# Two-stage transformer forward pass with convolution, latent and compressed attention

A Trainium2 kernel in Tile, and a series of changes to it. Each change is traced through the code, then its result is given.

The kernel keeps 512 tokens of width 1024 as eight `x` tiles in SBUF and runs normalisation, convolution, attention and feed-forward blocks over them in unrolled loops. Weight blocks and most activations are split from fp32 into a high and a low float32r part, and `mm` adds three TensorE products per block into a PSUM bank; ScalarE and VectorE empty the banks, and GpSimd takes part of the SBUF arithmetic. In `mlp`, most of the first weight matrix is multiplied by a Strassen-like scheme: `pair_sums` prepares activation sums, `pair_units` prepares weight sums, and `fast_pair` combines their products while `fill` interleaves the second matrix. Tiles come from pools in which tiles of one tag share a fixed number of slots, and PSUM is divided anew by `psum_phase`. Dependencies between tiles, and the release of a slot after its last reader, order the engines.

## The inputs

The reference program's inputs, by name, type and shape:

~~~text
x: float32 [1, 512, 1024]
p: float32 [1, 1, 512, 256]
positions: int32 [1, 512]
g_mix_pre: float32 [1, 1024]
w_in: float32 [1, 1024, 1696]
g_q_a: float32 [1, 384]
w_q_b: float32 [1, 384, 768]
g_kv_a: float32 [1, 256]
w_kv_b: float32 [1, 256, 1024]
conv_w: float32 [1, 31, 512]
conv_b: float32 [1, 512]
conv_ln_g: float32 [1, 512]
conv_ln_b: float32 [1, 512]
w_o: float32 [1, 1024, 1024]
g_mix_post: float32 [1, 1024]
g_ffn_pre: float32 [1, 1024]
w_ffn_gate: float32 [1, 1024, 2816]
w_ffn_up: float32 [1, 1024, 2816]
ffn_dw_w: float32 [1, 3, 2816]
ffn_dw_b: float32 [1, 2816]
w_ffn_down: float32 [1, 2816, 1024]
g_ffn_post: float32 [1, 1024]
w_ple_proj: float32 [1, 256, 1024]
g_ple: float32 [1, 1024]
w_ple_gate: float32 [1, 1024, 1024]
rel_bias_2: float32 [32, 16]
norm_mix_2: float32 [2, 1024]
norm_mlp_2: float32 [2, 1024]
mlp_w1_2: float32 [2, 1024, 4096]
mlp_w2_2: float32 [2, 4096, 1024]
a_w_in_2: float32 [1, 1024, 3072]
a_conv_w_2: float32 [1, 3, 1024]
a_w_out_2: float32 [1, 1024, 1024]
kv_norm_2: float32 [1024]
w_kv_2: float32 [1024, 1536]
cmp_pe_k_2: float32 [32, 64]
cmp_pe_v_2: float32 [32, 64]
phi_k_w1_2: float32 [2048, 256]
phi_k_w2_2: float32 [256, 64]
phi_v_w1_2: float32 [2048, 256]
phi_v_w2_2: float32 [256, 64]
b_w_qg_2: float32 [1, 1024, 1072]
b_w_o_2: float32 [1, 1024, 1024]
final_norm_2: float32 [1024]
~~~

## The kernel

This version passes the check below. Parts that the changes do not touch are left out, as marked.

~~~python
import math
import numpy as np
import concourse.bass as bass
from concourse import mybir
FT = mybir.dt.float32
FR = mybir.dt.float32r
I32 = mybir.dt.int32
OP = mybir.AluOpType
AF = mybir.ActivationFunctionType
PSUM = bass.MemoryType.PSUM
T = 512
D = 1024
KT = D // 128
MH = 8
NH = 16
DFF1 = 2816
FT1 = DFF1 // 128
DFF2 = 4096
EPS = 1e-6
BIG = 1.0e30
CW = 31
ALL = slice(0, T)
HALVES = (slice(0, T // 2), slice(T // 2, T))
CHUNKS = ((0, 3), (3, 5), (5, 7), (7, 8))
_NEXT = [[("q", 0), ("q", 1)], [("k",)], [("v",)], []]
def _with_out(c):
    return [*_NEXT[:2], _NEXT[2] + [("p", c, 0, 4)], _NEXT[3] + [("p", c, 4, 8)]]
TASKS = [*_NEXT, *_with_out(0), *_with_out(1), [], [], [("p", 2, 0, 2)], [("p", 2, 2, 8)]]
PLACE = (2, 0, 0, 0) * 3 + (0, 0, 0, 0)
SPREAD = (0, 0, 8, 16, 24, 30, 30, 30, 30)
_COLS = [("g_mix_pre", 8), ("g_q_a", 3), ("g_kv_a", 2), ("conv_w", 4 * CW), ("conv_b", 4),
# ... lines 32 to 41 left out
NCOL = _n
def _vec(v):
    return np.asarray(v).reshape(-1, 128).T
def _units(w):
    w = np.asarray(w)
    k, m = w.shape
    return np.ascontiguousarray(
        w.reshape(k // 128, 128, m // 128, 128).transpose(2, 1, 0, 3).reshape(m // 128, 128, k))
def _unit(w):
    w = np.asarray(w)
    k, m = w.shape
    return np.ascontiguousarray(w.reshape(k // 128, 128, m).transpose(1, 0, 2).reshape(128, -1))
# ... lines 54 to 71 left out
def _pack(I):
    f = np.float32
    A = {}
    A["x"] = np.ascontiguousarray(I["x"][0].T.reshape(KT, 128, T))
    A["p"] = np.ascontiguousarray(I["p"][0, 0].T.reshape(2, 128, T))
    A["pos"] = np.ascontiguousarray(np.asarray(I["positions"]).reshape(1, T))
    A["ident"] = np.eye(128, dtype=f)
    rep = np.zeros((64, 128), f)
    for c in range(128):
        rep[c % 32, c] = 1.0
        rep[32 + c % 32, c] = 1.0
    A["rep"] = rep
    q = np.arange(128)[:, None]
    k = np.arange(T)[None, :]
# ... lines 86 to 90 left out
    A["maskc"] = np.ascontiguousarray(
        np.where(okc, 0.0, BIG).astype(f).transpose(2, 3, 1, 0).reshape(128, 512))
    anyc = np.ones((128, 16), f)
    anyc[:31, :4] = 0.0
    A["anyc"] = anyc
    cols = {
        "g_mix_pre": _vec(I["g_mix_pre"][0]), "g_q_a": _vec(I["g_q_a"][0]),
        "g_kv_a": _vec(I["g_kv_a"][0]),
        "conv_w": np.asarray(I["conv_w"][0]).reshape(CW, 4, 128).transpose(2, 1, 0).reshape(128, -1),
        "conv_b": _vec(I["conv_b"][0]), "conv_ln_g": _vec(I["conv_ln_g"][0]),
        "conv_ln_b": _vec(I["conv_ln_b"][0]), "g_mix_post": _vec(I["g_mix_post"][0]),
        "g_ffn_pre": _vec(I["g_ffn_pre"][0]),
        "ffn_dw_w": np.asarray(I["ffn_dw_w"][0]).reshape(3, FT1, 128).transpose(2, 1, 0).reshape(128, -1),
        "ffn_dw_b": _vec(I["ffn_dw_b"][0]), "g_ffn_post": _vec(I["g_ffn_post"][0]),
        "g_ple": _vec(I["g_ple"][0]),
        "norm_mix0": _vec(I["norm_mix_2"][0]), "norm_mlp0": _vec(I["norm_mlp_2"][0]),
        "norm_mlp1": _vec(I["norm_mlp_2"][1]),
        "a_conv_w": np.asarray(I["a_conv_w_2"][0]).reshape(3, 8, 128).transpose(2, 1, 0).reshape(128, -1),
        "kv_norm": _vec(I["kv_norm_2"]), "norm_mix1": _vec(I["norm_mix_2"][1]),
        "final_norm": _vec(I["final_norm_2"]),
        "pe_k": np.asarray(I["cmp_pe_k_2"]).reshape(16, 128).T,
        "pe_v": np.asarray(I["cmp_pe_v_2"]).reshape(16, 128).T,
        "rope": _rope_consts(),
    }
    A["cols"] = np.ascontiguousarray(np.concatenate([np.asarray(cols[c]) for c, _ in _COLS], 1).astype(f))
    w = np.asarray(I["w_in"][0])
    parts = []
    for c in range(4):
# ... lines 119 to 123 left out
    A["w_kr"] = _unit(np.concatenate([kr, kr[:, swap]], 1))
    w = np.asarray(I["w_q_b"][0]).reshape(384, MH, 96)
    parts = []
    for h in range(MH):
        nope, rope = w[:, h, :64], w[:, h, 64:]
        parts += [nope, rope, rope[:, swap]] if h % 2 == 0 else [rope, rope[:, swap], nope]
    A["w_q_b"] = _units(np.concatenate(parts, 1))
    w = np.asarray(I["w_kv_b"][0]).reshape(256, MH, 128)
    A["w_kb"] = _unit(w[:, :, :64].reshape(256, 512))
    A["w_vb"] = _unit(w[:, :, 64:].reshape(256, 512))
    A["w_o"] = _units(I["w_o"][0])
    g, u = np.asarray(I["w_ffn_gate"][0]), np.asarray(I["w_ffn_up"][0])
    A["w_gate"] = _units(g)
    A["w_up"] = _units(u)
    w = np.asarray(I["w_ffn_down"][0])
    A["w_down0"] = _units(w[:1024])
    A["w_down1"] = _units(w[1024:2048])
# ... lines 141 to 145 left out
    for l in range(2):
        A[f"mlp1_{l}"] = _units(I["mlp_w1_2"][l])[:4]
        A[f"mlp1f_{l}"] = _blocks(I["mlp_w1_2"][l])
        w = np.asarray(I["mlp_w2_2"][l])
        for c in range(8):
            A[f"mlp2_{l}_{c}"] = _units(w[c * 512:(c + 1) * 512])
    w = np.asarray(I["w_kv_2"]).reshape(D, 6, 4, 64)
    A["w_raw"] = _units(np.concatenate([w[:, 0].reshape(D, 256), w[:, 1].reshape(D, 256)], 1))
    A["w_k"] = _units(np.concatenate([w[:, 2 + 2 * b, g_] for g_ in range(4) for b in range(2)], 1))
    A["w_v"] = _units(np.concatenate([w[:, 3 + 2 * b, g_] for g_ in range(4) for b in range(2)], 1))
    w = np.asarray(I["b_w_qg_2"][0])
    A["w_q"] = _units(w[:, :1024])
    A["w_g"] = _unit(w[:, 1024:])
    w = np.asarray(I["b_w_o_2"][0])
    for c, (a, b) in enumerate(CHUNKS[:-1]):
        A[f"b_o{c}"] = _units(w[128 * a:128 * b])
    A["b_o_last"] = _unit(w[128 * CHUNKS[-1][0]:])
    for s in "kv":
        w = np.asarray(I[f"phi_{s}_w1_2"])
        A[f"phi_{s}1"] = np.stack([_unit(w[256 * c:256 * c + 256]) for c in range(8)])
    w = np.asarray(I["phi_k_w2_2"])
    A["phi_k2"] = _unit(np.concatenate([w, w], 1))
    A["phi_v2"] = _unit(I["phi_v_w2_2"])
    bk = _buckets()
    rb = np.asarray(I["rel_bias_2"])
    dist = np.maximum(384 + q - k, 0)
    A["bias"] = np.ascontiguousarray(rb[bk[dist]].transpose(2, 0, 1))
    dc = np.maximum(qq - (n * 16 + 31), 0)
    bc = rb[bk[dc[:, :, 0, :]]]
    A["biasc"] = np.ascontiguousarray(
        bc.reshape(128, 4, 32, 4, 4).transpose(3, 4, 2, 1, 0).reshape(4, 128, 512))
    return A
def _body(tc, A, out):
    nc = tc.nc
    V, S, P, G = nc.vector, nc.scalar, nc.tensor, nc.gpsimd
    gp = tc.alloc_tile_pool(name="gp", bufs=1, reuse_waits="tile")
    wp = tc.alloc_tile_pool(name="wp", bufs=2, reuse_waits="tile")
    sp = tc.alloc_tile_pool(name="sp", bufs=2, reuse_waits="tile")
# ... lines 184 to 186 left out
    def psum_phase(name, **n):
        if ps[0] is not None:
            ps[0].release()
        ps[0] = tc.alloc_tile_pool(name=name, bufs=1, space=PSUM, reuse_waits="tile") if n else None
        banks.clear()
        banks.update(n)
    def pool(name, bufs=1, right=False):
        return tc.alloc_tile_pool(name=name, bufs=bufs, reuse_waits="tile",
                                  side="right" if right else "left")
    def temp_phase(name, right=True, at=None, **n):
        tp[:] = [at or pool(name, right=right), n]
    def scratch(tag):
        return tp[0].tile([128, T], FT, name=tag, bufs=tp[1][tag])
    def bank(tag):
        return ps[0].tile([128, T], FT, name=tag, bufs=banks[tag])
    x = [gp.tile([128, T], FT, name=f"x{k}") for k in range(KT)]
    cols = gp.tile([128, NCOL], FT, name="cols")
    nc.sync.dma_start(cols[:, :8], A["cols"][:, :8])
    nc.sync.dma_start(x[0], A["x"][0])
    ones = gp.tile([128, 1], FT, name="ones")
    V.memset(ones, 1.0)
    mhalf = gp.tile([128, 4], FT, name="mhalf")
    V.memset(mhalf, -0.5)
    warm = gp.tile([128, 4], FT, name="warm")
    S.activation(warm, mhalf, AF.Square)
    def col(name, i):
        c = _COL0[name] + i
        return cols[:, c:c + 1]
    def unit(src, gain=None, eng=V, pl=None, size=1024, bufs=(2, 2), dst=None, chunks=1):
        n = src.shape[-1]
        pl = pl or wp
        raw = pl.tile([128, size], FT, name="raw", bufs=bufs[0])[:, :n]
        for i in range(chunks):
            a = slice(i * n // chunks, (i + 1) * n // chunks)
            nc.sync.dma_start(raw[:, a], src[:, a])
        if gain is not None:
            r3 = raw.rearrange("p (k c) -> p k c", k=KT)
            c0 = _COL0[gain]
            G.tensor_tensor(r3, r3, cols[:, c0:c0 + KT, None].to_broadcast([128, KT, n // KT]), op=OP.mult)
        hi, lo = dst or (pl.tile([128, size], FR, name=w, bufs=bufs[1])[:, :n] for w in ("whi", "wlo"))
        for i in range(chunks):
            a = slice(i * n // chunks, (i + 1) * n // chunks)
            S.copy(hi[:, a], raw[:, a])
            eng.tensor_tensor(lo[:, a], raw[:, a], hi[:, a], op=OP.subtract)
        return hi, lo
    def split(src, h, l, scale=None, eng=None):
        if scale is None:
            S.copy(h, src)
            (eng or V).tensor_tensor(l, src, h, op=OP.subtract)
        else:
            S.activation(h, src, AF.Copy, scale=scale)
            V.scalar_tensor_tensor(l, src, scale, h, op0=OP.mult, op1=OP.subtract)
        return h, l
    def split_in(pl, tag, src, scale=None, bufs=None, eng=None):
        h = pl.tile([128, T], FR, name=tag + "h", bufs=bufs)
        l = pl.tile([128, T], FR, name=tag + "l", bufs=bufs)
        return split(src, h, l, scale, eng)
    def mm(acc, u, acts, m=128, c0=0, cols_=128, first=True, last=True, ts=None):
        hi, lo = u
        n = len(acts)
        if ts is not None:
            acc, acts = acc[:, ts], [(h[:, ts], l[:, ts]) for h, l in acts]
        for k, (h, l) in enumerate(acts):
            s = slice(k * cols_ + c0, k * cols_ + c0 + m)
            P.matmul(acc, hi[:, s], h, start=first and k == 0, stop=False)
            P.matmul(acc, hi[:, s], l, start=False, stop=False)
            P.matmul(acc, lo[:, s], h, start=False, stop=last and k == n - 1)
    def gemms(us, acts):
        accs = [bank("mm") for _ in us]
        return accs, [lambda a=a, u=u, ts=ts: mm(a, u, acts, ts=ts) for ts in HALVES for a, u in zip(accs, us)]
    def gemm(src, acts, u=None, tag="mm"):
        acc = bank(tag)
        mm(acc, u or unit(src), acts)
        return acc
    B11, B12, B21, B22, T1, T3, T2, T4 = range(8)
    def pair_sums(k, gain, pl, tpl):
        b, s = [pl.tile([128, 1024], FT, name=f"y{p}").rearrange("p (a t) -> p a t", a=4) for p in "hl"]
        for i in range(2):
            S.activation(b[:, 2 * i:2 * i + 2], x[k + i].rearrange("p (a t) -> p a t", a=2), AF.Copy,
                         scale=col(gain, k + i))
        V.tensor_tensor(s[:, 0], b[:, B11], b[:, B12], op=OP.subtract)
        V.tensor_tensor(s[:, 1], b[:, B22], b[:, B12], op=OP.subtract)
        V.scalar_tensor_tensor(s[:, 2], s[:, 0], -1.0, b[:, B22], op0=OP.mult, op1=OP.subtract)
        V.scalar_tensor_tensor(s[:, 3], s[:, 2], -1.0, b[:, B21], op0=OP.mult, op1=OP.subtract)
        return split(s, *(tpl.tile([128, 4, T // 2], FR, name=f"xt{k}{p}") for p in "hl"))
    def slots(tiles, sums):
        return [[p[:, ts] for p in t] for t in tiles for ts in HALVES] + [[p[:, i] for p in sums] for i in range(4)]
    def pair_units(src, pl):
        a, s = [wp.tile([128, 1024], FT, name="raw", bufs=2) for _ in range(2)]
        z = pl.tile([128, 512], FT, name="zraw")
        nc.sync.dma_start(s, src[:, 1024:2048])
        nc.gpsimd.dma_start(s, src[:, 2048:3072], accum_op=OP.add)
        nc.sync.dma_start(a, src[:, :1024])
        nc.sync.dma_start(z, src[:, 3072:])
        ua, us = [split(r, *(wp.tile([128, 1024], FR, name=w, bufs=2) for w in ("whi", "wlo"))) for r in (a, s)]
        uz = split(z, *(pl.tile([128, 512], FR, name=f"z{p}") for p in "hl"))
        uy = [pl.tile([128, 1024], FR, name=f"y{p}") for p in "hl"]
        a = a[:, 512:]
        V.tensor_tensor(z, s[:, 512:], z, op=OP.add)
        split(z, *(p[:, :512] for p in uy))
        V.tensor_tensor(a, z, a, op=OP.add)
        split(a, *(p[:, 512:] for p in uy))
        return ua, us, uy, uz
    def fast_pair(us, xps, pl, fill):
        ua, us_, uy, uz = us
        H = T // 2
        y1 = bank("y1")[:, :H]
        y4 = bank("mm")[:, :H]
        y2 = bank("mm")[:, :H]
        def prod(acc, u, c0, slot, first):
            hi, lo = u
            for j, xp in enumerate(xps):
                h, l = xp[slot]
                s = slice(c0 + 128 * j, c0 + 128 * j + 128)
                P.matmul(acc, hi[:, s], h, start=first and j == 0, stop=False, skip_group_check=True)
                P.matmul(acc, hi[:, s], l, start=False, stop=False, skip_group_check=True)
                P.matmul(acc, lo[:, s], h, start=False, stop=j == 3, skip_group_check=True)
        def copy(acc):
            t = pl.tile([128, H], FT, name="yc", bufs=4)
            S.copy(t, acc)
            return t
        prod(y1, ua, 0, B11, True)
        p1 = copy(y1)
        prod(y4, us_, 0, T1, True)
        p5 = copy(y4)
        prod(y2, ua, 512, B21, True)
        t1 = tmp()
        V.tensor_tensor(t1[:, :H], y2, p1, op=OP.add)
        prod(y1, uy, 0, T2, False)
        u2 = copy(y1)
        prod(y4, uy, 512, B22, False)
        V.tensor_tensor(t1[:, H:], y4, u2, op=OP.add)
        yield t1
        fill()
        prod(y1, us_, 512, T3, False)
        t2 = tmp()
        V.tensor_tensor(t2[:, H:], y1, p5, op=OP.add)
        fill()
        prod(y1, uz, 0, T4, False)
        S.copy(t2[:, :H], y1)
        yield t2
        fill()
        fill()
    class SumSq:
        def __init__(self, n, fast=False, whole=False):
            self.n, self.k, self.sum, self.last, self.fast = n, [0, 0], None, [None, None], fast
            self.whole = whole
        def add(self, src, ts=ALL):
            hs = [i for i in range(2) if ts in (ALL, HALVES[i])]
            k = self.k[hs[0]]
            if k == 0:
                self.sum = self.sum or scratch("ssq")
                S.activation(self.sum[:, ts], src[:, ts], AF.Square)
            else:
                s = scratch("sq")
                S.activation(s[:, ts], src[:, ts], AF.Square)
                if k < self.n - 1 or self.whole:
                    a = self.sum[:, ts]
                    (V if k >= self.n - 2 or self.fast else G).tensor_tensor(a, a, s[:, ts], op=OP.add)
                else:
                    for i in hs:
                        self.last[i] = s
            for i in hs:
                self.k[i] += 1
        def rstd(self, scale=None, ts=ALL):
            p = bank("t")
            b0, n = ts.start // 128, (ts.stop - ts.start) // 128
            for i in range(n):
                b = b0 + i
                tiles = [self.sum] if self.whole else [self.sum, self.last[b // 2]]
                for j, a in enumerate(tiles):
                    P.matmul(p[:, i:i + 1], a[:, b * 128:(b + 1) * 128], ones, start=j == 0, stop=a is tiles[-1])
            mv = sp.tile([128, 4], FT, name="mv")[:, :n]
            if scale is None:
                V.tensor_scalar(mv, p[:, :n], 1.0 / (128 * self.n), EPS, op0=OP.mult, op1=OP.add)
            else:
                scale = scale[:, b0:b0 + n]
                V.scalar_tensor_tensor(mv, p[:, :n], 1.0 / (128 * self.n), scale, op0=OP.mult, op1=OP.mult)
                V.tensor_tensor(mv, mv, scale, op=OP.mult)
                V.tensor_scalar(mv, mv, EPS, None, op0=OP.add)
            y = sp.tile([128, 4], FT, name="y")[:, :n]
            G.tensor_tensor(y, mv, mhalf[:, :n], op=OP.pow)
            a = sp.tile([128, 4], FT, name="a")[:, :n]
            V.tensor_tensor(a, mv, y, op=OP.mult)
            V.tensor_tensor(a, a, y, op=OP.mult)
            V.tensor_scalar(a, a, -0.5, 1.5, op0=OP.mult, op1=OP.add)
            r = sp.tile([128, 4], FT, name="r", bufs=4)[:, :n]
            V.tensor_tensor(r, y, a, op=OP.mult)
            if scale is not None:
                V.tensor_tensor(r, r, scale, op=OP.mult)
            return r
    def rows(c, p=None, ts=ALL):
        p = p or bank("t")
        for i in range((ts.stop - ts.start) // 128):
            a = ts.start + i * 128
            P.transpose(p[:, a:a + 128], c[:, i:i + 1].to_broadcast([128, 128]), ident)
        return p
    def row_tile(c, square=False):
        r = sp.tile([128, T], FT, name="R", bufs=2)
        S.activation(r, rows(c), AF.Square if square else AF.Copy)
        return r
# ... lines 388 to 393 left out
    def tmp():
        return scratch("tmp")
    def softmax(pl, passes, tab, gate, bufs):
        nm = pl.tile([128, 4], FT, name="nm", bufs=bufs)
        rs = pl.tile([128, 4], FT, name="rs", bufs=bufs)
        c = pl.tile([128, 4], FT, name="cf", bufs=bufs)
        w = [None] * 4
        pw = pl.tile([128, 1280], FT, name="pw", bufs=bufs)
# ... lines 402 to 423 left out
    def weigh(pl, w, vst, o, first, last):
        segs = ((0,), (1,), (2, 3)) if first else ((2, 3), (1,), (0,))
        for js in segs:
# ... lines 427 to 434 left out
            h = pl.tile([128, T], FR, name="pth", bufs=3)
            l = pl.tile([128, T], FR, name="ptl", bufs=3)
# ... lines 437 to 442 left out
    def fold(pl, o, dst, par, ts=ALL, copy=S.copy):
        t = pl.tile([128, T], FT, name="fold", bufs=1)
        a, b = (slice(0, 64), slice(64, 128)) if par == 0 else (slice(64, 128), slice(0, 64))
        copy(t[a, ts], o[b, ts])
        V.tensor_tensor(dst[a, ts], o[a, ts], t[a, ts], op=OP.add)
    def post_norm(src, F, gain, xg, scale=None, ts=ALL):
        for k in range(KT):
            t = tmp()[:, ts]
# ... lines 451 to 454 left out
    def parts(pl, n, bufs=None):
        return [[pl.tile([128, T], FR, name=(f"xg{p}" if bufs else f"xg{k}{p}"), bufs=bufs) for p in "hl"]
                for k in range(n)]
    psum_phase("ps0", mm=6, t=2)
    mx = pool("mx")
    qa = [[mx.tile([128, T], FR, name=f"qa{c}{p}") for p in "hl"] for c in range(3)]
    kva = [[mx.tile([128, T], FR, name=f"kva{c}{p}") for p in "hl"] for c in range(2)]
    temp_phase("tp1", right=False, tmp=3, ssq=2, sq=3)
    cp = [mx.tile([128, CW - 1 + T], FT, name=f"cp{c}") for c in range(4)]
    rope = [mx.tile([128, T], FT, name=f"rope{par}") for par in range(2)]
# ... lines 465 to 472 left out
    for k in range(KT):
# ... lines 474 to 479 left out
        h, l = (xgp.tile([128, T], FR, name=f"xg{k}{p}") for p in "hl")
# ... lines 481 to 486 left out
    ident = gp.tile([128, 128], FT, name="ident")
# ... lines 488 to 490 left out
    mask = gp.tile([128, T], FT, name="mask")
    nc.sync.dma_start(mask, A["mask"])
    conv_y = [None] * 4
    def conv_taps(c, ks=range(CW - 1)):
        with tc.high_priority(offset=-5000):
            for k in ks:
                w = col("conv_w", c * CW + k)
                if c % 2 == 0:
                    t = mx.tile([128, T], FT, name="tap", bufs=2)
# ... lines 500 to 503 left out
    def conv_in(c):
        pg = gemm(A["w_in"][2 * c], xg, first.pop(0) if first else None)
        pa = gemm(A["w_in"][2 * c + 1], xg, first.pop(0) if first else None)
        gt = tmp()
        V.tensor_tensor(gt, pg, R1, op=OP.mult)
        S.activation(gt, gt, AF.Sigmoid)
        V.tensor_tensor(gt, gt, R1, op=OP.mult)
        V.tensor_tensor(cp[c][:, CW - 1:], pa, gt, op=OP.mult)
        conv_y[c] = mx.tile([128, T], FT, name=f"cy{c}")
        S.activation(conv_y[c], cp[c][:, CW - 1:], AF.Identity, bias=col("conv_b", c),
                     scale=col("conv_w", c * CW + CW - 1))
    for c in range(3):
        conv_in(c)
        conv_taps(c)
    rope_sc = 96.0 ** -0.5
    posi = xgp.tile([64, T], I32, name="posi")
    nc.sync.dma_start(posi, bass.AP(tensor=A["pos"].tensor, offset=A["pos"].offset, ap=[[0, 64], [1, T]]))
    posf = xgp.tile([64, T], FT, name="posf")
    V.tensor_copy(posf, posi)
    rep = gp.tile([64, 128], FT, name="rep")
    nc.sync.dma_start(rep, A["rep"])
    MAGIC = 12582912.0
    C1 = 6.28125
# ... lines 527 to 529 left out
    n = xgp.tile([64, T], FT, name="rn")
# ... lines 531 to 537 left out
    V.tensor_scalar(tb, tb, ph, None, op0=OP.add)
    V.tensor_scalar(tb, tb, 3.1415925, -3.1415925, op0=OP.min, op1=OP.max)
    S.activation(tb, tb, AF.Sin)
    V.tensor_scalar(tb, tb, sg, None, op0=OP.mult)
    S.copy(rope[0][64:], tb)
    sk = SumSq(2)
    for c in range(2):
        acc = gemm(A["w_in"][8 + c], xg)
        sk.add(acc)
        split(acc, *kva[c], col("g_kv_a", c))
# ... lines 548 to 550 left out
    kt_ = xgp.tile([64, T], FT, name="kr")
    V.tensor_tensor(kt_, acc[:64], rope[1][:64], op=OP.mult)
    V.tensor_tensor(kt_, kt_, R1[:64], op=OP.mult)
    sq_ = SumSq(3)
    for c in range(3):
        acc = gemm(A["w_in"][10 + c], xg)
        sq_.add(acc)
        split(acc, *qa[c], col("g_q_a", c))
    prep = bank("mm")
    P.matmul(prep, rep, kt_, start=True, stop=True)
    krr = split_in(mx, "krr", prep)
    ck = sk.rstd(r1)
    Fk = row_tile(ck)
    cq = sq_.rstd(r1)
    Fq = row_tile(cq)
    for par in range(2):
        V.scalar_tensor_tensor(rope[par], rope[par], -rope_sc, Fq, op0=OP.mult, op1=OP.mult)
    tq = rope
    conv_in(3)
    xgp.release()
    psum_phase("ps1", mm=3, s=2, t=2, o=1)
    at = pool("at1", right=True)
    ukb = unit(A["w_kb"], dst=[at.tile([128, 1024], FR, name=f"ukb{p}") for p in "hl"])
    uvb = unit(A["w_vb"])
    vt = at.tile([128, 4, MH // 2, 192], FT, name="vt")
    G.memset(vt[:, :, :, 64:128], 0.0)
    for i in range(4):
# ... lines 578 to 584 left out
        a4 = acc.rearrange("p (h e d) -> p h e d", h=MH // 2, e=2)
        for par in range(2):
            S.activation(vt[:, i, :, 128 * par:128 * par + 64], a4[:, :, par], AF.Copy, scale=ck[:, i:i + 1])
    def weigh1(w, vst, o, par):
        for js in ((0,), (1,), (2, 3)):
# ... lines 590 to 592 left out
            for j in js:
                seg.append((j, n))
                for i in range(j, 4):
                    P.transpose(t[:, n:n + 128], w[i][:, 128 * j:128 * j + 128], ident)
                    n += 128
            p = at.tile([128, T], FT, name="pt", bufs=3)
            S.copy(p[:, :n], t[:, :n])
            for j, a in seg:
                P.matmul(o[:, 128 * j:], vst(j), p[:, a:a + 128 * (4 - j)], start=par == 0 and j == 0,
                         stop=par == 1 and j == 3)
    cs = []
    def conv_norm(part):
        if part == 0:
# ... lines 606 to 610 left out
            for i in range(4):
                P.matmul(p[:, i:i + 1], s12[:, i * 128:(i + 1) * 128], ones, start=True, stop=True)
            mu = sp.tile([128, 4], FT, name="mu")
            V.tensor_scalar(mu, p[:, :4], 1.0 / 512, None, op0=OP.mult)
            MU = tmp()
# ... lines 616 to 619 left out
        else:
            RL = tmp()
            S.copy(RL, rows(ss.rstd()))
            for c in range(4):
                V.tensor_tensor(conv_y[c], conv_y[c], RL, op=OP.mult)
                S.activation(conv_y[c], conv_y[c], AF.Silu, scale=col("conv_ln_g", c), bias=col("conv_ln_b", c))
                h = mx.tile([128, T], FR, name=f"cs{c}")
                l = mx.tile([128, CW - 1 + T], FR, name=f"cp{c}")
# ... lines 628 to 635 left out
    for hp in range(MH // 2):
# ... lines 637 to 639 left out
        kf = at.tile([128, T], FT, name="kf", bufs=1)
        V.tensor_tensor(kf, acc, Fk, op=OP.mult)
        for par in range(2):
            a = slice(0, 64) if par == 0 else slice(64, 128)
            b = slice(64, 128) if par == 0 else slice(0, 64)
            kh = at.tile([128, T], FR, name="kh", bufs=4)
            kl = at.tile([128, T], FR, name="kl", bufs=4)
# ... lines 647 to 651 left out
        for par in range(2):
# ... lines 653 to 658 left out
            qf = at.tile([128, T], FT, name="qf", bufs=1)
            begin = V.tensor_tensor(qf, acc, tq[par], op=OP.mult)
            qh = at.tile([128, T], FR, name="qh", bufs=2)
            ql = at.tile([128, T], FR, name="ql", bufs=2)
# ... lines 663 to 680 left out
    e = [ep.tile([128, T], FT, name=f"e{k}") for k in range(KT)]
# ... lines 682 to 684 left out
    mix = [cv.tile([128, T], FT, name=f"mix{m}") for m in range(KT)]
# ... lines 686 to 699 left out
    F = []
# ... lines 701 to 709 left out
    for k in range(2):
        t = cv.tile([128, T], FT, name="pin", bufs=2)
# ... lines 712 to 714 left out
    def embed(ms, pl):
        for m in ms:
            u = [pl.tile([128, 256], FR, name=f"up{p}", bufs=2) for p in "hl"]
# ... lines 718 to 728 left out
    u1 = [unit(A[w][1], dst=[up.tile([128, 1024], FR, name=f"{w}{p}") for p in "hl"], eng=G)
          for w in ("w_gate", "w_up")]
    acc0, steps = gemms(u0 + u1[:1], xg)
    F = rows(r, None, HALVES[1])
# ... lines 733 to 740 left out
    dn = [ff.tile([128, T], FT, name=f"dn{k}") for k in range(KT)]
# ... lines 742 to 745 left out
    for ch in range(3):
        hid = []
        for f in range(8 * ch, min(8 * ch + 8, FT1)):
            pg, pu = ahead.pop(0) if f < 2 else gate_up(f)
            gpad = ff.tile([128, 2 + T], FT, name="gpad", bufs=2)
# ... lines 751 to 769 left out
    for m in range(3, 8):
        dst = [ff.tile([128, 768], FR, name=f"ud{m}{p}") for p in "hl"] if m < 6 else None
        ud[m] = unit(A["w_down2"][m], dst=dst)
    acc = {m: bank("mm") for m in ud}
    F = []
# ... lines 775 to 785 left out
    for m in range(2, 4):
        u1.append([unit(A["w_ple_gate"][m][:, 512 * i:512 * i + 512],
                        dst=[ff.tile([128, T], FR, name="hid" + p, bufs=10) for p in "hl"]) for i in range(2)])
# ... lines 789 to 797 left out
    F = rows(r, None, HALVES[1])
# ... lines 799 to 804 left out
    RE = row_tile(se.rstd())
    ff.release()
    def gated(k, acc, e=e):
# ... lines 808 to 811 left out
        V.tensor_tensor(x[k], x[k], t, op=OP.add)
    sx = SumSq(8, whole=True)
    for m in range(KT):
        gated(m, ahead.pop(0) if ahead else gemm(A["w_ple_gate"][m], xg))
        sx.add(x[m])
    r4 = sx.rstd()
    tp[0].release()
    ep.release()
    temp_phase("tp4", tmp=4, ssq=2, sq=3)
    md = pool("md", right=True)
    xg = parts(xgp, KT, 9)
    for k in range(KT):
        split(x[k], *xg[k], col("norm_mix0", k))
    R4 = row_tile(r4)
    R4s = row_tile(r4, square=True)
    hid = []
    for c in range(KT):
        pc = gemm(A["a_in"][8 + c], xg)
        pu = gemm(A["a_in"][16 + c], xg)
        pb = gemm(A["a_in"][c], xg)
        t = tmp()
        V.tensor_tensor(t, pc, R4s, op=OP.mult)
        gpad = md.tile([128, 2 + T], FT, name="gpad", bufs=2)
# ... lines 835 to 841 left out
        V.tensor_tensor(y, pb, y, op=OP.mult)
        hid.append(split_in(md, "hid", y, bufs=9))
    sx = SumSq(8, whole=True)
    for m in range(KT):
        acc = gemm(A["a_out"][m], hid)
        t = tmp()
        V.tensor_tensor(t, acc, R4, op=OP.mult)
        V.tensor_tensor(x[m], x[m], t, op=OP.add)
        sx.add(x[m])
    def mlp(l, md, xg, sx, full, finished, ready=None, ahead=()):
        sw = pool(f"sw{l}")
        tpl = pool(f"xt{l}")
        hids = [[None] * 4 for _ in range(8)]
        def half_unit(src, dst=None):
            return unit(src, pl=sw, size=512, bufs=(2, 3), dst=dst)
        def first(f):
            acc = bank("mm")
            for i in range(2):
                mm(acc, half_unit(A[f"mlp1_{l}"][f][:, 512 * i:512 * i + 512]), xg[4 * i:4 * i + 4],
                   first=i == 0, last=i == 1)
            return acc
        def pair_weights(c, p):
            return pair_units(A[f"mlp1f_{l}"][2 * c + p], sw)
        accs = [ahead.pop(0) if ahead else first(f) for f in range(2)]
        R = row_tile(sx.rstd())
        def finished_tile(f, acc, op):
            t = tmp()
            V.scalar_tensor_tensor(t, acc, 0.0, R, op0=op, op1=OP.mult)
            S.activation(t, t, AF.Square)
            hids[f // 4][f % 4] = split_in(md, "hid", t, bufs=9)
        def second(c, m):
            acc = bank("mm")
            mm(acc, half_unit(A[f"mlp2_{l}_{c}"][m]), hids[c])
            V.tensor_tensor(x[m], acc, x[m], op=OP.add)
        for f in range(2):
            finished_tile(f, accs[f], OP.max)
        xps = [slots(xg[k:k + 2], pair_sums(k, f"norm_mlp{l}", sw, tpl)) for k in range(0, KT, 2)]
        us = pair_weights(1, 0)
        for f in range(2, 4):
            finished_tile(f, first(f), OP.max)
        for c in range(1, 8):
            fill = [(c - 1, m) for m in range(KT if c < 7 else full)]
            for p in range(2):
                for i, t in enumerate(fast_pair(us or pair_weights(c, p), xps, md,
                                                lambda: fill and second(*fill.pop(0)))):
                    finished_tile(4 * c + 2 * p + i, t, OP.min if i else OP.max)
                us = None
        sx = SumSq(8)
        for m in range(full):
            second(7, m)
            if ready:
                ready(m, ALL)
            sx.add(x[m])
        ms = range(full, KT)
        us = {}
        for m in ms:
            dst = m > full and [wp.tile([128, 1024], FR, name=w, bufs=2) for w in ("whi", "wlo")]
            us[m] = [half_unit(A[f"mlp2_{l}_{c}"][m], dst and [d[:, 512 * i:512 * i + 512] for d in dst])
                     for i, c in enumerate((6, 7))]
        accs = {m: bank("mm") for m in ms}
        r = []
        for ts, order in zip(HALVES, ([*ms], [*ms[-2:], *ms[:-2]])):
            for m in order:
                for i, u in enumerate(us[m]):
                    mm(accs[m], u, hids[6 + i], first=i == 0, last=i == 1, ts=ts)
                V.tensor_tensor(x[m][:, ts], accs[m][:, ts], x[m][:, ts], op=OP.add)
                if ready:
                    ready(m, ts)
                sx.add(x[m], ts)
            r.append(sx.rstd(ts=ts))
        for i, ts in enumerate(HALVES):
            finished(r[i], ts)
        tpl.release()
        sw.release()
    xgp.release()
    xgp = pool("xg5")
# ... lines 918 to 921 left out
    R5 = sp.tile([128, T], FT, name="R", bufs=2)
    def shared(m, ts):
        if m == len(xs):
            xs.append([xgp.tile([128, T], FR, name=f"xg{m}{p}") for p in "hl"])
        split(x[m][:, ts], *(p[:, ts] for p in xs[m]))
    def shared_norm(c, ts):
        S.copy(R5[:, ts], rows(c, None, ts)[:, ts])
    psum_phase("ps2m", y1=2, mm=4, t=2)
    mlp(0, md, xg, sx, 5, shared_norm, shared)
    md.release()
    tp[0].release()
    b2 = pool("b2")
    at = pool("at2")
    def keys(g):
        acc = bank("mm")
        mm(acc, unit(A["w_k"][g], "kv_norm"), xs)
        f = at.tile([128, T], FT, name="pf", bufs=2)
        V.tensor_tensor(f, acc, R5, op=OP.mult)
        kk = []
        h, l = split_in(at, "st", f, bufs=1, eng=G)
        for b in range(2):
            kh = at.tile([128, T], FR, name="kh", bufs=4)
            kl = at.tile([128, T], FR, name="kl", bufs=4)
            for half in range(2):
                nc.sync.dma_start(kh[64 * half:64 * half + 64].bitcast(FT), h[64 * b:64 * b + 64].bitcast(FT))
                nc.sync.dma_start(kl[64 * half:64 * half + 64].bitcast(FT), l[64 * b:64 * b + 64].bitcast(FT))
            kk.append((kh, kl))
        return kk
    def values(g):
        acc = bank("mm")
        mm(acc, unit(A["w_v"][g], "kv_norm"), xs)
        f = at.tile([128, T], FT, name="pf", bufs=2)
# ... lines 954 to 957 left out
        v = at.tile([128, 4, 2, 128], FR, name="vt", bufs=2)
        split(t.rearrange("p (i b d) -> p i b d", i=4, b=2), v[:, :, :, :64], v[:, :, :, 64:])
        return v
    def queries(g, hp):
        acc = bank("mm")
        mm(acc, unit(A["w_q"][2 * g + hp], "norm_mix1"), xs)
        f = at.tile([128, T], FT, name="pf", bufs=2)
        V.scalar_tensor_tensor(f, acc, -0.125, R5, op0=OP.mult, op1=OP.mult)
        h, l = split_in(at, "st", f, bufs=1, eng=G)
        qs = []
        for par in range(2):
            a = slice(64 * par, 64 * par + 64)
            q = at.tile([128, T], FR, name="q", bufs=6)
            nc.sync.dma_start(q[:64].bitcast(FT), h[a].bitcast(FT))
            nc.sync.dma_start(q[64:].bitcast(FT), l[a].bitcast(FT))
            qs.append(q)
        return qs
    kc = [b2.tile([128, 608], FR, name=f"kc{i}") for i in range(2)]
    for t in kc:
        G.memset(t.bitcast(FT), 0.0)
    vz = b2.tile([128, 4, 4, 128], FR, name="vz")
    G.memset(vz.rearrange("p g a b -> p (g a b)").bitcast(FT), 0.0)
    gcol = b2.tile([128, 4, 48], FT, name="gcol")
    anyc = b2.tile([128, 16], FT, name="anyc")
    nc.scalar.dma_start(anyc, A["anyc"])
    maskc = b2.tile([128, T], FT, name="maskc")
    nc.scalar.dma_start(maskc, A["maskc"])
    cl = pool("cl", right=True)
    cm = pool("cm", right=True)
    def raw(s, accs):
        fh = cm.tile([128, 16, 4, 32], FR, name="fh" + s)
        fl = cm.tile([128, 16, 4, 32], FR, name="fl" + s)
        for t in (fh, fl):
            V.memset(t[:, :, 1:, 31].bitcast(FT), 0.0)
        pe = cols[:, _COL0["pe_" + s]:_COL0["pe_" + s] + 16]
        S.copy(fh[:, :, 0, 31], pe)
        V.tensor_tensor(fl[:, :, 0, 31], pe, fh[:, :, 0, 31], op=OP.subtract)
        for gp2 in range(2):
            acc = accs()
            r = cm.tile([128, T], FT, name="kvraw")
            V.tensor_tensor(r, acc, R5, op=OP.mult)
            for gg in range(2):
                g = 2 * gp2 + gg
                src = r[64 * gg:64 * gg + 64]
                for par in range(2):
                    for hf in range(2):
                        v = src[:, 16 * hf:16 * hf + 496].rearrange(
                            "p (n k two) -> p k n two", n=31, k=8)[:, :, :, par]
                        dh = fh[64 * par:64 * par + 64, 8 * hf:8 * hf + 8, g, :31]
                        dl = fl[64 * par:64 * par + 64, 8 * hf:8 * hf + 8, g, :31]
                        S.copy(dh, v)
                        V.tensor_tensor(dl, v, dh, op=OP.subtract)
        return fh, fl
    def hidden(s, fh, fl, fill):
        acc = bank("s")
        for c in range(8):
            if fill and c % 2 == 0:
                fill.pop(0)()
            u = unit(A[f"phi_{s}1"][c], pl=cm, size=512, bufs=(4, 3))
            for k in range(2):
                h, l = [f[:, 2 * c + k].rearrange("p a b -> p (a b)") for f in (fh, fl)]
                w = slice(256 * k, 256 * k + 256)
                P.matmul(acc[:, :256], h, u[0][:, w], start=c == 0 and k == 0, stop=False)
                P.matmul(acc[:, :256], h, u[1][:, w], start=False, stop=False)
                P.matmul(acc[:, :256], l, u[0][:, w], start=False, stop=c == 7 and k == 1)
        f = cl.tile([128, 256], FT, name="hf")
        S.copy(f, acc[:, :256])
        t = bank("t")
        for m in range(2):
            P.transpose(t[:, 128 * m:128 * m + 128], f[:, 128 * m:128 * m + 128], ident)
        rep_ = 1 if s == "k" else 4
        hh = cl.tile([128, 2, 128 * rep_], FR, name="hh" + s)
        hl = cl.tile([128, 2, 128 * rep_], FR, name="hl" + s)
        for m in range(2):
            b = cl.tile([128, 1], FT, name="peb", bufs=2)
            V.tensor_copy(b, t[:, 128 * m + 31:128 * m + 32])
            y = cl.tile([128, 128], FT, name="hy", bufs=2)
            S.activation(y, t[:, 128 * m:128 * m + 128], AF.Silu, bias=b)
            if s == "k":
                split(y, hh[:, m], hl[:, m])
            else:
                four = [z[:, m].rearrange("p (g j n) -> p g j n", g=4, j=4) for z in (hh, hl)]
                split(y.rearrange("p (g n) -> p g n", g=4)[:, :, None, :].to_broadcast([128, 4, 4, 32]), *four)
        return hh, hl
    def gates():
# ... lines 1043 to 1045 left out
        f = at.tile([128, T], FT, name="pf", bufs=2)[:48]
# ... lines 1047 to 1089 left out
    def compressed(g):
        tb = aw.tile([128, T], FT, name="tc", bufs=1)
        nc.sync.dma_start(tb, A["biasc"][g])
        V.tensor_tensor(tb, maskc, tb, op=OP.subtract)
        s = bank("s")
        for j in range(4):
            for e_ in range(2):
                a = 128 * g + 96 - 32 * j
                P.matmul(s, kc[e_][:, a:a + 128], qs[g][j], start=j + e_ == 0, stop=j + e_ == 4)
        V.tensor_tensor(tb, s, tb, op=OP.add)
        st = bank("t")
        for i in range(4):
            P.transpose(st[:, 128 * i:128 * i + 128], tb[:, 128 * i:128 * i + 128], ident)
        t3 = tb.rearrange("p (a n) -> p a n", n=32)
        s3 = st.rearrange("p (a n) -> p a n", n=32)
        nm = aw.tile([128, 16], FT, name="nmc", bufs=1)
        V.tensor_reduce(nm, s3, axis=mybir.AxisListType.X, op=OP.min)
        V.tensor_tensor(t3, s3, nm[:, :, None].to_broadcast([128, 16, 32]), op=OP.subtract)
        S.activation(tb, tb, AF.Exp, scale=-1.0)
        rs = nm
        V.tensor_reduce(rs, t3, axis=mybir.AxisListType.X, op=OP.add)
        V.reciprocal(rs, rs)
        V.tensor_tensor(rs, rs, anyc, op=OP.mult)
        gc = gcol[:, :, 12 * g:12 * g + 12].rearrange("p i (j b) -> p i j b", b=3)
        r4 = rs.rearrange("p (i j) -> p i j", i=4)
        V.tensor_tensor(r4, r4, gc[:, :, :, 0], op=OP.mult)
        V.tensor_tensor(t3, t3, rs[:, :, None].to_broadcast([128, 16, 32]), op=OP.mult)
        t = bank("t")
        for i in range(4):
            P.transpose(t[:, 128 * i:128 * i + 128], tb[:, 128 * i:128 * i + 128], ident)
        return split_in(aw, "pc", t, bufs=2)
# ... lines 1121 to 1127 left out
    def head(g, j, of):
        h = 4 * g + j
        tb = aw.tile([128, T], FT, name="tb", bufs=2)
        nc.sync.dma_start(tb, A["bias"][h])
        G.tensor_tensor(tb, mask, tb, op=OP.subtract)
        o = bank("o")
        place = PLACE[4 * g + j]
        def blocks(n):
            if n == place:
                for e_ in range(2):
                    P.matmul(o, vz[:, g, j, :], pcs[g][e_], start=n == 0 and e_ == 0, stop=n == 2 and e_ == 1)
        for b in range(2):
            blocks(b)
            k = kk[g][b]
            w = softmax(aw, ((qs[g][j], k[0]), (qs[g][j], k[1])), tb,
                        lambda i: gcol[:, i, 3 * h + 1 + b:3 * h + 2 + b], 3)
            weigh(aw, w, lambda jt: vt[g][:, jt, b, :], o, b == 0 and place > 0, b == 1 and place < 2)
        blocks(2)
        if h < NH - 1:
            fold(aw, o, of, j % 2)
        return o
    pcs[0] = compressed(0)
    for g in range(4):
        for j in range(4):
            if j % 2 == 0:
                of = aw.tile([128, T], FT, name="of", bufs=1)
            o = head(g, j, of)
            if j % 2 == 1:
                if g < 3 or j < 3:
                    obs.append(split_in(al, "ob", of, bufs=4, eng=G))
            with tc.high_priority(offset=-100):
                for f, *a in TASKS[4 * g + j]:
# ... lines 1160 to 1164 left out
                    else:
                        (kk if f == "k" else vt)[g + 1] = (keys if f == "k" else values)(g + 1)
            if g < 3 and j == 2:
                pcs[g + 1] = compressed(g + 1)
    psum_phase("ps4", y1=2, mm=4, t=2)
    last = unit(A["b_o_last"], dst=[aw.tile([128, 1280], FR, name="pw", bufs=3)[:, :1024] for _ in range(2)])
    u0 = [unit(A["mlp1_1"][m]) for m in range(2)]
    xg = parts(xgp, KT)
    obs.append([al.tile([128, T], FR, name=f"ob{p}", bufs=4) for p in "hl"])
    for ts in HALVES:
        fold(aw, o, of, 1, ts, copy=V.tensor_copy)
        h, l = (p[:, ts] for p in obs[-1])
        V.tensor_copy(h, of[:, ts])
        V.tensor_tensor(l, of[:, ts], h, op=OP.subtract)
    ahead = steps = None
    for ts in HALVES:
        for m in range(KT):
            acc = bank("t")
            mm(acc, last, obs[-1:], c0=128 * m, cols_=1024, ts=ts)
            xm = x[m][:, ts]
            V.tensor_tensor(xm, acc[:, ts], xm, op=OP.add)
            split(xm, *(p[:, ts] for p in xg[m]), col("norm_mlp1", m))
            sx.add(x[m], ts)
        if not ahead:
            ahead, steps = gemms(u0, xg)
        steps.pop(0)()
        steps.pop(0)()
    aw.release()
    al.release()
    at.release()
    b2.release()
    temp_phase("tp5", tmp=4, ssq=2, sq=3)
    md = pool("md5", right=True)
    def finish(c, ts):
        t = [md.tile([128, 2, T // 2], FT, name="hidh", bufs=9) for _ in range(4)]
        for k in range(KT):
            S.activation(t[k // 2][:, k % 2], x[k][:, ts], AF.Copy, scale=col("final_norm", k))
        RF = rows(c, None, ts)[:, ts]
# ... lines 1203 to 1205 left out
            if k % 2:
                (nc.scalar if k == 5 else nc.sync).dma_start(
                    out.rearrange("k p t -> p k t")[:, k - 1:k + 1, ts], tk)
    mlp(1, md, xg, sx, 5, finish, ahead=ahead)
    md.release()
    psum_phase("")
    tp[0].release()
    for p_ in (xgp, sp, wp, gp):
        p_.release()
def kernel(**inputs):
# ... lines 1216 to 1220 left out
    A = {n: nc.dram_tensor(n, a.shape, mybir.dt.from_np(a.dtype), kind="ExternalInput").ap()
         for n, a in arrays.items()}
    out = nc.dram_tensor("out_0_dram", (KT, 128, T), FT, kind="ExternalOutput").ap()
    with _tile.TileContext(nc, schedule_with_timeline_sim=True) as tc:
        _body(tc, A, out)
    r = _run(nc, [arrays], core_ids=[0])
    o = r.results[0]["out_0_dram"]
    return np.ascontiguousarray(o.reshape(D, T).T)[None]
~~~

## The check

Each version is built for the chip and then run in the instruction-level simulator with its race detector on. The run must end, and the outputs must be finite and agree with the reference within bounds. A version can fail by a data race (a PSUM bank conflict among them), a semaphore race, a deadlock, NaN or inf, wrong values, a read of memory that it has not written, or a refusal by the build. The simulator fills memory that was never written with NaN and refuses most reads of bytes that still belong to an earlier tile. Tile gives a tile its slot at its first write; tiles of one tag take their slots in the order in which the code first writes them, while other ready work may be reordered; a deadlock over slots is found when the kernel is built.

## Change 1, to the kernel above

~~~diff
--- before.py
+++ after.py
@@ -908,9 +908,7 @@
                 if ready:
                     ready(m, ts)
                 sx.add(x[m], ts)
-            r.append(sx.rstd(ts=ts))
-        for i, ts in enumerate(HALVES):
-            finished(r[i], ts)
+            finished(sx.rstd(ts=ts), ts)
         tpl.release()
         sw.release()
     xgp.release()
~~~

The change makes `mlp` call `finished` for each half as soon as that half's `rstd` exists, instead of after both halves are done. Two things are to be checked: whether the `hidh` slots that `finish` takes for the first half can be released by the second half's matmuls over `hids`, and whether the `t` banks used by `rows` and the second `rstd` are each released in time.

`finish` asks for four `hidh` tiles per half, from the tag that `split_in(md, "hid", t, bufs=9)` fills. At the tail of layer 1 eight of the nine slots belong to `hids[6]` and `hids[7]`, which `mm` reads in both halves; the ninth returned when the eight `fill` calls of `c = 6` drained `hids[5]`. So the first `finish` fills one tile and three wait for second-half matmuls. Those read `us` and `hids` and write columns 256:512 of `accs`; the adds behind them write columns 256:512 of `x[m]`, while `finish` reads columns 0:256. None needs a `hidh` tile, so they go ahead of the waiting activations and free eight slots.

The two `t` banks are taken in the order `rstd`, `rows`, `rstd`, `rows`. Each `rstd` bank has one reader, `V.tensor_scalar(mv, p[:, :n]`, which waits for nothing in `finish`. Even with `RF` keeping its bank throughout, the second `rstd` and then the second `rows` pass through the other one. In layer 0, `shared_norm` uses no `hidh` and empties its bank with one `S.copy`.

Verdict: it passes the check.

Result: the version passed the check.

## Change 2, to the kernel above

~~~diff
--- before.py
+++ after.py
@@ -852,8 +852,8 @@
         sw = pool(f"sw{l}")
         tpl = pool(f"xt{l}")
         hids = [[None] * 4 for _ in range(8)]
-        def half_unit(src, dst=None):
-            return unit(src, pl=sw, size=512, bufs=(2, 3), dst=dst)
+        def half_unit(src):
+            return unit(src, pl=sw, size=512, bufs=(2, 3))
         def first(f):
             acc = bank("mm")
             for i in range(2):
@@ -864,6 +864,7 @@
             return pair_units(A[f"mlp1f_{l}"][2 * c + p], sw)
         accs = [ahead.pop(0) if ahead else first(f) for f in range(2)]
         R = row_tile(sx.rstd())
+        us = pair_weights(1, 0)
         def finished_tile(f, acc, op):
             t = tmp()
             V.scalar_tensor_tensor(t, acc, 0.0, R, op0=op, op1=OP.mult)
@@ -876,7 +877,6 @@
         for f in range(2):
             finished_tile(f, accs[f], OP.max)
         xps = [slots(xg[k:k + 2], pair_sums(k, f"norm_mlp{l}", sw, tpl)) for k in range(0, KT, 2)]
-        us = pair_weights(1, 0)
         for f in range(2, 4):
             finished_tile(f, first(f), OP.max)
         for c in range(1, 8):
@@ -893,11 +893,8 @@
                 ready(m, ALL)
             sx.add(x[m])
         ms = range(full, KT)
-        us = {}
-        for m in ms:
-            dst = m > full and [wp.tile([128, 1024], FR, name=w, bufs=2) for w in ("whi", "wlo")]
-            us[m] = [half_unit(A[f"mlp2_{l}_{c}"][m], dst and [d[:, 512 * i:512 * i + 512] for d in dst])
-                     for i, c in enumerate((6, 7))]
+        us = {m: [half_unit(A[f"mlp2_{l}_{c}"][m]) if m < KT - 1 else
+                  unit(A[f"mlp2_{l}_{c}"][m]) for c in (6, 7)] for m in ms}
         accs = {m: bank("mm") for m in ms}
         r = []
         for ts, order in zip(HALVES, ([*ms], [*ms[-2:], *ms[:-2]])):
~~~

The change moves the first `pair_weights(1, 0)` ahead of `pair_sums`, and takes the last weight units from `half_unit` or `wp` without a `dst`. Two things are to be checked: whether the `yh` and `yl` slots in `sw` can serve `pair_sums` while `us` awaits `fast_pair`, and whether three `whi` and `wlo` slots suffice for the units of `m` 5 and 6.

`pair_units` writes `uy` into tags `yh` and `yl` of `sw`, and `pair_sums` takes `b` and `s` from the same tags of the same pool. `pool(f"sw{l}")` gives each of these tags one slot. The moved call stands before `xps`, so `uy` is written first and holds both slots. Beside the subtractions in `split`, its readers are matmuls of `fast_pair`, among them `prod(y1, uy, 0, T2, False)`. `T2` is index 6 of `slots`, the third pair sum, and `prod` reads it for every entry of `xps`.

The circle is then closed in layer 0. The first `S.activation(b[:, 2 * i:2 * i + 2]` of `pair_sums` waits for `yh`, one slot of one held by `uy`. `uy` waits for the `T2` product. That product waits for the split of `s`, and `s` is computed from `b`. The later call that used to fill `us` is gone, so `uy` keeps these readers.

The tail asks for four half units of three `whi` slots. Both halves of `m = 5` need only `us[5]`, `hids` and `accs[5]`, so they can run early and free slots; no circle forms there.

Verdict: it deadlocks.

Result: the version deadlocked.

~~~text
DeadlockException: Deadlock detected!
Tile yh_7251 (needed by I-7253, InstActivation from kernel.py::265) is waiting for a slot of tag 'yh' (without tag= or offset=, a tile's tag is its name) of pool 'sw0' (bufs=1); all of that tag's slots are held by yh_7229.
Tile zraw_7802 (needed by I-7806, InstDMACopy from kernel.py::280) is waiting for a slot of tag 'zraw' (without tag= or offset=, a tile's tag is its name) of pool 'sw0' (bufs=1); all of that tag's slots are held by zraw_7582.
Tile raw_7801 (needed by I-7803, InstDMACopy from kernel.py::277) is waiting for a slot of tag 'raw' (without tag= or offset=, a tile's tag is its name) of pool 'wp' (bufs=2); all of that tag's slots are held by raw_7580, raw_7581.
[cut]
~~~

## Change 3, on top of change 1

~~~diff
--- before.py
+++ after.py
@@ -551,6 +551,9 @@
     kt_ = xgp.tile([64, T], FT, name="kr")
     V.tensor_tensor(kt_, acc[:64], rope[1][:64], op=OP.mult)
     V.tensor_tensor(kt_, kt_, R1[:64], op=OP.mult)
+    prep = bank("mm")
+    P.matmul(prep, rep, kt_, start=True, stop=True)
+    krr = split_in(mx, "krr", prep)
     sq_ = SumSq(3)
     for c in range(3):
         acc = gemm(A["w_in"][10 + c], xg)
@@ -848,62 +851,42 @@
         V.tensor_tensor(t, acc, R4, op=OP.mult)
         V.tensor_tensor(x[m], x[m], t, op=OP.add)
         sx.add(x[m])
-    def mlp(l, md, xg, sx, full, finished, ready=None, ahead=()):
+    def mlp(l, md, xg, r, full, finished, ready=None, ahead=()):
+        R = row_tile(r)
+        sx = SumSq(8)
         sw = pool(f"sw{l}")
         tpl = pool(f"xt{l}")
         hids = [[None] * 4 for _ in range(8)]
-        def half_unit(src, dst=None):
-            return unit(src, pl=sw, size=512, bufs=(2, 3), dst=dst)
-        def first(f):
-            acc = bank("mm")
-            for i in range(2):
-                mm(acc, half_unit(A[f"mlp1_{l}"][f][:, 512 * i:512 * i + 512]), xg[4 * i:4 * i + 4],
-                   first=i == 0, last=i == 1)
-            return acc
-        def pair_weights(c, p):
-            return pair_units(A[f"mlp1f_{l}"][2 * c + p], sw)
-        accs = [ahead.pop(0) if ahead else first(f) for f in range(2)]
-        R = row_tile(sx.rstd())
-        def finished_tile(f, acc, op):
+        def hidden_tile(f, acc, op):
             t = tmp()
             V.scalar_tensor_tensor(t, acc, 0.0, R, op0=op, op1=OP.mult)
             S.activation(t, t, AF.Square)
             hids[f // 4][f % 4] = split_in(md, "hid", t, bufs=9)
+        def unit2(c, m):
+            return unit(A[f"mlp2_{l}_{c}"][m], pl=sw, size=512, bufs=(2, 3))
         def second(c, m):
-            acc = bank("mm")
-            mm(acc, half_unit(A[f"mlp2_{l}_{c}"][m]), hids[c])
+            acc = gemm(None, hids[c], unit2(c, m))
             V.tensor_tensor(x[m], acc, x[m], op=OP.add)
-        for f in range(2):
-            finished_tile(f, accs[f], OP.max)
         xps = [slots(xg[k:k + 2], pair_sums(k, f"norm_mlp{l}", sw, tpl)) for k in range(0, KT, 2)]
-        us = pair_weights(1, 0)
-        for f in range(2, 4):
-            finished_tile(f, first(f), OP.max)
+        for f in range(4):
+            hidden_tile(f, ahead.pop(0) if ahead else gemm(A[f"mlp1_{l}"][f], xg), OP.max)
         for c in range(1, 8):
-            fill = [(c - 1, m) for m in range(KT if c < 7 else full)]
+            fill = [(c - 1, m) for m in range(KT)]
             for p in range(2):
-                for i, t in enumerate(fast_pair(us or pair_weights(c, p), xps, md,
-                                                lambda: fill and second(*fill.pop(0)))):
-                    finished_tile(4 * c + 2 * p + i, t, OP.min if i else OP.max)
-                us = None
-        sx = SumSq(8)
+                us = pair_units(A[f"mlp1f_{l}"][2 * c + p], sw)
+                for i, t in enumerate(fast_pair(us, xps, md, lambda: second(*fill.pop(0)))):
+                    hidden_tile(4 * c + 2 * p + i, t, OP.min if i else OP.max)
         for m in range(full):
             second(7, m)
             if ready:
                 ready(m, ALL)
             sx.add(x[m])
         ms = range(full, KT)
-        us = {}
-        for m in ms:
-            dst = m > full and [wp.tile([128, 1024], FR, name=w, bufs=2) for w in ("whi", "wlo")]
-            us[m] = [half_unit(A[f"mlp2_{l}_{c}"][m], dst and [d[:, 512 * i:512 * i + 512] for d in dst])
-                     for i, c in enumerate((6, 7))]
+        us = {m: unit2(7, m) if m < KT - 1 else unit(A[f"mlp2_{l}_7"][m]) for m in ms}
         accs = {m: bank("mm") for m in ms}
-        r = []
         for ts, order in zip(HALVES, ([*ms], [*ms[-2:], *ms[:-2]])):
             for m in order:
-                for i, u in enumerate(us[m]):
-                    mm(accs[m], u, hids[6 + i], first=i == 0, last=i == 1, ts=ts)
+                mm(accs[m], us[m], hids[7], ts=ts)
                 V.tensor_tensor(x[m][:, ts], accs[m][:, ts], x[m][:, ts], op=OP.add)
                 if ready:
                     ready(m, ts)
@@ -924,8 +907,9 @@
         split(x[m][:, ts], *(p[:, ts] for p in xs[m]))
     def shared_norm(c, ts):
         S.copy(R5[:, ts], rows(c, None, ts)[:, ts])
+    r5 = sx.rstd()
     psum_phase("ps2m", y1=2, mm=4, t=2)
-    mlp(0, md, xg, sx, 5, shared_norm, shared)
+    mlp(0, md, xg, r5, 4, shared_norm, shared)
     md.release()
     tp[0].release()
     b2 = pool("b2")
@@ -1165,8 +1149,8 @@
             if g < 3 and j == 2:
                 pcs[g + 1] = compressed(g + 1)
     psum_phase("ps4", y1=2, mm=4, t=2)
-    last = unit(A["b_o_last"], dst=[aw.tile([128, 1280], FR, name="pw", bufs=3)[:, :1024] for _ in range(2)])
-    u0 = [unit(A["mlp1_1"][m]) for m in range(2)]
+    last = unit(A["b_o_last"], eng=G)
+    u0 = [unit(A["mlp1_1"][0], eng=G)]
     xg = parts(xgp, KT)
     obs.append([al.tile([128, T], FR, name=f"ob{p}", bufs=4) for p in "hl"])
     for ts in HALVES:
@@ -1186,7 +1170,7 @@
         if not ahead:
             ahead, steps = gemms(u0, xg)
         steps.pop(0)()
-        steps.pop(0)()
+    r6 = sx.rstd()
     aw.release()
     al.release()
     at.release()
@@ -1204,7 +1188,7 @@
             if k % 2:
                 (nc.scalar if k == 5 else nc.sync).dma_start(
                     out.rearrange("k p t -> p k t")[:, k - 1:k + 1, ts], tk)
-    mlp(1, md, xg, sx, 5, finish, ahead=ahead)
+    mlp(1, md, xg, r6, 4, finish, ahead=ahead)
     md.release()
     psum_phase("")
     tp[0].release()
~~~

The change rewrites `mlp` to take a finished `rstd`, use whole units, drain each `fill` list and leave four tiles to the tail, and adds a second `prep` and `krr`. Two things are to be checked: whether the `whi` and `wlo` slots hold all four tail units through both halves, and whether `r5` and `r6` are computed from complete sums with a `t` bank available.

`ms = range(full, KT)` with `full` 4 covers tiles 4 to 7. Tiles 4, 5 and 6 take `unit2(7, m)`, three units for the three `whi` and `wlo` slots of `sw`; tile 7 takes `unit`, one of two slots in `wp`. The earlier `second(7, m)` units each feed one `gemm` and return. All four tail units thus stay through both halves, and `accs` uses four of four `mm` banks. `fast_pair` calls `fill` four times in each of two passes, so its eight entries are consumed exactly and `hids[6]` is finished.

`r5` follows the eight `sx.add(x[m])` of the `a_out` loop and uses the `t` tag that `row_tile(r4)` used. `r6` follows both passes over `HALVES`, eight adds each, before `aw.release()`; every `acc = bank("t")` there is freed by its add into `xm`. Both results rest in tag `r` of `sp`, with four slots, until `row_tile(r)`. `u0` holds one unit, so `gemms` returns two steps and one pop per half runs both. The repeated `krr` is split from an unchanged `kt_`.

Verdict: it passes the check.

Result: the version passed the check.

## Change 4, to the kernel above

~~~diff
--- before.py
+++ after.py
@@ -161,7 +161,7 @@
         A[f"b_o{c}"] = _units(w[128 * a:128 * b])
     A["b_o_last"] = _unit(w[128 * CHUNKS[-1][0]:])
     for s in "kv":
-        w = np.asarray(I[f"phi_{s}_w1_2"])
+        w = np.asarray(I[f"phi_{s}_w1_2"]).reshape(2, 16, 64, 256).transpose(1, 0, 2, 3).reshape(2048, 256)
         A[f"phi_{s}1"] = np.stack([_unit(w[256 * c:256 * c + 256]) for c in range(8)])
     w = np.asarray(I["phi_k_w2_2"])
     A["phi_k2"] = _unit(np.concatenate([w, w], 1))
@@ -999,14 +999,11 @@
             for gg in range(2):
                 g = 2 * gp2 + gg
                 src = r[64 * gg:64 * gg + 64]
-                for par in range(2):
-                    for hf in range(2):
-                        v = src[:, 16 * hf:16 * hf + 496].rearrange(
-                            "p (n k two) -> p k n two", n=31, k=8)[:, :, :, par]
-                        dh = fh[64 * par:64 * par + 64, 8 * hf:8 * hf + 8, g, :31]
-                        dl = fl[64 * par:64 * par + 64, 8 * hf:8 * hf + 8, g, :31]
-                        S.copy(dh, v)
-                        V.tensor_tensor(dl, v, dh, op=OP.subtract)
+                for hf in range(2):
+                    v = src[:, 16 * hf:16 * hf + 496].rearrange("p (n k) -> p k n", n=31)
+                    dh, dl = [f[64 * hf:64 * hf + 64, :, g, :31] for f in (fh, fl)]
+                    S.copy(dh, v)
+                    V.tensor_tensor(dl, v, dh, op=OP.subtract)
         return fh, fl
     def hidden(s, fh, fl, fill):
         acc = bank("s")
~~~

The change reorders the rows of the `phi` first-layer weights and fills `fh` and `fl` by window half instead of by position parity. Two things are to be checked: whether the `pe_k` and `pe_v` columns copied into column 31 follow the same row order as the weights, and whether the new view `v` puts each position at the partition and index that `hidden` multiplies.

The new weight order is `reshape(2, 16, 64, 256).transpose(1, 0, 2, 3)`, so row 128·k + 64·hf + d belongs to window position 16·hf + k. The columns `pe_k` and `pe_v` are still `reshape(16, 128).T`: partition 64·hf + d of column k holds position 2k + hf. `S.copy(fh[:, :, 0, 31], pe)` puts them into column 31, and `hidden` multiplies them by the reordered weights. The two orders agree where 2k + hf = 16·hf + k, which is only k = 0 with hf = 0 and k = 15 with hf = 1. Thirty of the 32 position rows meet the weights of another position.

The new `v` gives `v[d, k, n]` = source token 16·hf + 16·n + k, stored at partition 64·hf + d and index k. `hidden` takes index `2 * c + k` with the same 128-row block of the weights, so the window columns are right.

Column 31 becomes `b`, the bias of `S.activation(y, t[:, 128 * m:128 * m + 128], AF.Silu, bias=b)`. That bias is wrong for every window, for keys and values alike, and shifts the compressed branch of the output.

Verdict: it gives wrong values.

Result: the version gave wrong values.

~~~text
output 0 (1, 512, 1024): relative error 8.121e-02 (under 2e-2 is asked for); farthest at (0, 265, 292): -0.5893126130104065 for -0.067289799451828
~~~

## Change 5, on top of change 3

~~~diff
--- before.py
+++ after.py
@@ -559,9 +559,6 @@
         acc = gemm(A["w_in"][10 + c], xg)
         sq_.add(acc)
         split(acc, *qa[c], col("g_q_a", c))
-    prep = bank("mm")
-    P.matmul(prep, rep, kt_, start=True, stop=True)
-    krr = split_in(mx, "krr", prep)
     ck = sk.rstd(r1)
     Fk = row_tile(ck)
     cq = sq_.rstd(r1)
@@ -1149,8 +1146,8 @@
             if g < 3 and j == 2:
                 pcs[g + 1] = compressed(g + 1)
     psum_phase("ps4", y1=2, mm=4, t=2)
-    last = unit(A["b_o_last"], eng=G)
-    u0 = [unit(A["mlp1_1"][0], eng=G)]
+    last = unit(A["b_o_last"], dst=[aw.tile([128, 1280], FR, name="pw", bufs=3)[:, :1024] for _ in range(2)])
+    u0 = [unit(A["mlp1_1"][m]) for m in range(2)]
     xg = parts(xgp, KT)
     obs.append([al.tile([128, T], FR, name=f"ob{p}", bufs=4) for p in "hl"])
     for ts in HALVES:
~~~

The change deletes the later `prep` and `krr` block, splits `last` into `pw` tiles of `aw`, and prepares two units in `u0`. Two things are to be checked: whether the `pw` slots are free of `softmax` readers when `last` is written, and whether the loop over `HALVES` runs every step that `gemms` returns before `mlp` reads the tiles in `ahead`.

`last` takes two `pw` tiles of `aw`, a tag with three slots that `softmax` fills for each head. The weights of the last head are read by `weigh`, and those reads wait for nothing in `last`, so its first writes get their slots once the reads end.

`u0` now has two units. `gemms` builds its list with `for ts in HALVES` outside and the pairs of `accs` and `us` inside, so `steps` holds four entries: columns 0:256 of both tiles, then columns 256:512 of both. The version it starts from has a single `steps.pop(0)()` per half. Two pops run, and they are the two entries for columns 0:256. Columns 256:512 of both `mm` tiles are never written in phase `ps4`.

`mlp` then takes `ahead.pop(0)`, and `V.scalar_tensor_tensor(t, acc, 0.0, R, op0=op, op1=OP.mult)` reads all 512 columns. The upper half is PSUM that the attention phase's tiles occupied, so the simulator refuses the read. The Trainium skill's PSUM page says that bytes a matmul does not write keep their old data; a chip would compute with stale data.

Verdict: it reads memory that it has not written, or goes out of bounds.

Result: the version read memory that it had not written, or went out of bounds.

~~~text
RuntimeError: Attempt to read data for psum tensor mm_14878 (id: 633) accessed memory that's potentially conflicting with
  - s_14546 (line 201, 
~~~
